# A change to a kernel

A Trainium2 kernel in Tile. Each change is traced through the code before it is run; then its result is given, and at the end why.

## The inputs

From the reference program:

~~~python
D_MODEL = 1024
BATCH = 1
SEQ = 512
DEPTH = 2
RET_HEADS = 4
RET_DK = 128
RET_DV = 256
RET_QK = RET_HEADS * RET_DK
RET_V = RET_HEADS * RET_DV
RET_CHUNK = 128
ROPE_BASE = 10000.0
SB_HEADS = 8
SB_DH = 64
SB_W = SB_HEADS * SB_DH
SB_BLOCK = 128
FF = ((8 * D_MODEL + 3 * 256 - 1) // (3 * 256)) * 256
NORM_EPS = 1e-6
IN_SPLITS = (RET_QK, RET_QK, RET_V, RET_V, SB_W, SB_W, SB_W, D_MODEL, D_MODEL)
IN_COLS = sum(IN_SPLITS)
kernel_name = "hybrid_retention_stickbreaking_gated"
_drawn_inputs = setup_inputs
def setup_inputs(seed: int = 0) -> dict:
    key = jax.random.key(seed)
    ks = jax.random.split(key, 10)
    f32 = jnp.float32
    def w(k, shape, fan_in):
        return jax.random.normal(k, shape, f32) * (fan_in ** -0.5)
    return {
        "x": jax.random.normal(ks[0], (BATCH, SEQ, D_MODEL), f32),
        "norm_mix": 1.0 + 0.02 * jax.random.normal(ks[1], (DEPTH, D_MODEL), f32),
        "w_in": w(ks[2], (DEPTH, D_MODEL, IN_COLS), D_MODEL),
        "w_ret_o": w(ks[3], (DEPTH, RET_V, D_MODEL), RET_V),
        "w_sb_o": w(ks[4], (DEPTH, SB_W, D_MODEL), SB_W),
        "w_out": w(ks[5], (DEPTH, D_MODEL, D_MODEL), D_MODEL),
        "norm_ffn": 1.0 + 0.02 * jax.random.normal(ks[6], (DEPTH, D_MODEL), f32),
        "w_gate_up": w(ks[7], (DEPTH, D_MODEL, 2 * FF), D_MODEL),
        "w_down": w(ks[8], (DEPTH, FF, D_MODEL), FF),
        "norm_final": 1.0 + 0.02 * jax.random.normal(ks[9], (D_MODEL,), f32),
    }
def setup_inputs(seed=0):
    import zlib
    import numpy as np
    out = dict(_drawn_inputs(seed))
    spreads = {}
    factors = {'norm_ffn': 2.759, 'norm_final': 2.853}
    for name, (base, spread) in spreads.items():
        noise = np.random.default_rng([zlib.crc32(name.encode()), seed]).standard_normal(out[name].shape)
        drawn = base * np.exp(spread * noise) if base else spread * noise
        out[name] = __import__('jax').numpy.asarray(drawn.astype(out[name].dtype))
    for name, factor in factors.items():
        out[name] = (out[name] * factor).astype(out[name].dtype)
    return out
~~~

## The kernel

This version passes the check below.

~~~python
from contextlib import ExitStack
import numpy as np
import concourse.bass as bass
import concourse.tile as tile
from concourse import mybir
from concourse._compat import with_exitstack
F32 = mybir.dt.float32
F32R = mybir.dt.float32r
I32 = mybir.dt.int32
BF16 = mybir.dt.bfloat16
AF = mybir.ActivationFunctionType
ALU = mybir.AluOpType
P = 128
D = 1024
T = 512
L = 2
KC = D // P
NT = T // P
RH, DK, DV = 4, 128, 256
SH, SD = 8, 64
FF = 2816
NF = FF // P
EPS = 1e-6
NEG = -1e30
ORDER = "S0 A0 B0 C0 S1 T0 U0+A1 V0+B1 C1 S2 T1 U1+A2 V1+B2 C2 S3 T2 U2+A3 V2+B3 C3 -0 T3 U3 V3"
WARM = 8
DOWN = [(0, 8), (8, 15), (15, 22)]
class Trunk:
    def __init__(self, ctx, tc):
        self.tc, self.nc = tc, tc.nc
        pool = lambda name, bufs, **k: ctx.enter_context(tc.tile_pool(name=name, bufs=bufs, **k))
        self.const = pool("const", 1)
        self.wp = pool("wp", 3)
        self.low = pool("low", 33)
        self.rawp = pool("rawp", 3)
        self.res = pool("res", 1)
        self.sm = pool("sm", 2)
        self.slots = pool("slots", 39)
        self.psg = pool("psg", 4, space=bass.MemoryType.PSUM)
        self.psa = pool("psa", 4, space=bass.MemoryType.PSUM)
    def unit(self, src, n=1024):
        nc = self.nc
        raw = self.rawp.tile([P, 1024], F32, name="raw", tag="raw")
        with self.tc.issue_after(self.last_load):
            nc.sync.dma_start(out=raw[:, :n], in_=src)
        hi = self.wp.tile([P, 1024], F32R, name="whi", tag="whi")
        self.last_hi = nc.scalar.activation(hi[:, :n], raw[:, :n], AF.Copy).ins
        lo = self.wp.tile([P, 1024], F32R, name="wlo", tag="wlo")
        nc.vector.tensor_tensor(out=lo[:, :n], in0=raw[:, :n], in1=hi[:, :n], op=ALU.subtract)
        return hi, lo
    def slot(self, name, dt=F32, low=False):
        return (self.low if low else self.slots).tile([P, T], dt, name=name, tag="low" if low else "slot")
    def bank(self):
        return self.psg.tile([P, T], F32, name="g", tag="g")
    def abank(self):
        return self.psa.tile([P, T], F32, name="a", tag="a")
    def mm3(self, out, ah, al, bh, bl, start, stop):
        mm = self.nc.tensor.matmul
        mm(out, lhsT=ah, rhs=bh, start=start, stop=False)
        mm(out, lhsT=ah, rhs=bl, start=False, stop=False)
        self.last_mm = mm(out, lhsT=al, rhs=bh, start=False, stop=stop).ins
    def feature_tile(self, src, xs, ps=None, first=True, last=True, off=0):
        n = len(xs)
        hi, lo = self.unit(src, n * P) if not isinstance(src, tuple) else src
        if ps is None:
            ps = self.bank()
        for c, (xh, xl) in enumerate(xs):
            s = slice(off + c * P, off + (c + 1) * P)
            self.mm3(ps, hi[:, s], lo[:, s], xh, xl, first and c == 0, last and c == n - 1)
        return ps
    def token_tiles(self, srcs, xs, beside):
        ps = [self.bank() for _ in range(NT)]
        for u, src in enumerate(srcs):
            hi, lo = self.unit(src)
            for t in range(NT):
                for c in range(2):
                    xh, xl = xs[2 * u + c]
                    ts, s = slice(t * P, (t + 1) * P), slice(c * T, (c + 1) * T)
                    first, last = u == 0 and c == 0, u == KC // 2 - 1 and c == 1
                    self.mm3_swapped(ps[t], xh[:, ts], xl[:, ts], hi[:, s], lo[:, s], first, last)
            if u < len(srcs) - 1:
                beside()
        return ps
    def mm3_swapped(self, out, ah, al, bh, bl, start, stop):
        mm = self.nc.tensor.matmul
        mm(out, lhsT=ah, rhs=bh, start=start, stop=False)
        mm(out, lhsT=al, rhs=bh, start=False, stop=False)
        mm(out, lhsT=ah, rhs=bl, start=False, stop=stop)
    def rsqrt(self, v, new, on_act=False):
        nc = self.nc
        a, y = new("rs_a"), new("rs_y")
        yi = y.bitcast(I32)
        nc.vector.tensor_single_scalar(out=yi, in_=v.bitcast(I32), scalar=1, op=ALU.logical_shift_right)
        nc.vector.tensor_scalar(out=yi, in0=yi, scalar1=-1, scalar2=0x5F3759DF, op0=ALU.mult, op1=ALU.add)
        for _ in range(3):
            if on_act:
                nc.scalar.activation(a, y, AF.Square)
            else:
                nc.vector.tensor_tensor(out=a, in0=y, in1=y, op=ALU.mult)
            nc.vector.scalar_tensor_tensor(out=a, in0=a, scalar=-0.5, in1=v, op0=ALU.mult, op1=ALU.mult)
            nc.vector.scalar_tensor_tensor(out=y, in0=a, scalar=1.5, in1=y, op0=ALU.add, op1=ALU.mult)
        return y
    def rms_rows(self, acc, width, on_act=True):
        ps = self.abank()
        for i, part in enumerate(self.split(acc, "acc")):
            self.nc.tensor.matmul(ps, lhsT=self.onesr, rhs=part, start=i == 0, stop=i == 1)
        v = self.slot("rs_v")
        self.nc.vector.tensor_scalar(out=v, in0=ps, scalar1=1.0 / width, scalar2=EPS, op0=ALU.mult, op1=ALU.add)
        return self.rsqrt(v, self.slot, on_act)
    def rms_tokens(self, accs, width, ts=range(NT)):
        n = len(ts)
        ps = self.bank()
        for j, t in enumerate(ts):
            for i, acc in enumerate(accs):
                self.nc.tensor.matmul(ps[:, j : j + 1], lhsT=acc[:, t * P : (t + 1) * P], rhs=self.ones[:, 0:1], start=i == 0, stop=i == len(accs) - 1)
        nc, new = self.nc, lambda name: self.sm.tile([P, NT], F32, name=name, tag=name)[:, :n]
        v, r, a, y = new("rs_v"), new("rs_r"), new("rs_a"), new("rs_y")
        nc.scalar.activation(r, ps[:, :n], AF.Sqrt, bias=self.eps, scale=1.0 / width)
        nc.vector.tensor_scalar(out=v, in0=ps[:, :n], scalar1=1.0 / width, scalar2=EPS, op0=ALU.mult, op1=ALU.add)
        nc.vector.reciprocal(y, r)
        nc.vector.tensor_tensor(out=a, in0=y, in1=y, op=ALU.mult)
        nc.vector.scalar_tensor_tensor(out=a, in0=a, scalar=-0.5, in1=v, op0=ALU.mult, op1=ALU.mult)
        nc.vector.scalar_tensor_tensor(out=y, in0=a, scalar=1.5, in1=y, op0=ALU.add, op1=ALU.mult)
        return y
    def start_norm(self, which):
        self.norm_col = which
        self.acc = None
        self.xs = []
    def feed(self, c, square=True, keep=lambda ins: ins):
        nc, x, g = self.nc, self.x[c], self.norms[:, self.norm_col * KC + c : self.norm_col * KC + c + 1]
        xh = self.slot("xh", F32R, True)
        self.last_feed = keep(nc.scalar.activation(xh, x, AF.Copy, scale=g)).ins
        xl = self.slot("xl", F32R, True)
        keep(nc.vector.scalar_tensor_tensor(out=xl, in0=x, scalar=g, in1=xh, op0=ALU.mult, op1=ALU.subtract))
        self.xs.append((xh, xl))
        if square:
            self.square(c)
    def load_start(self, xT, norms, wq):
        nc, keep = self.nc, self.tc.keep_in_program_order
        keep(nc.scalar.preload_act_table_set("natural_log_exp_and_others"))
        z, ps = self.sm.tile([P, T], BF16, name="zeros", tag="zeros", bufs=1), self.abank()
        nc.vector.memset(z, 0.0)
        for _ in range(WARM):
            nc.tensor.matmul(ps, lhsT=z[:, :P], rhs=z, start=True, stop=True)
        def load(t, src):
            self.last_load = keep(nc.sync.dma_start(out=t, in_=src)).ins
        def part(c, lo, hi):
            raw, (h, l), s = raws[c], self.first[c], slice(lo, hi)
            load(raw[:, s], wq[c][:, s])
            keep(nc.scalar.activation(h[:, s], raw[:, s], AF.Copy))
            keep(nc.vector.tensor_tensor(out=l[:, s], in0=raw[:, s], in1=h[:, s], op=ALU.subtract))
        self.first = [(self.slot("whi", F32R), self.slot("wlo", F32R)) for _ in range(KC)]
        raws = [self.slot("raw") for _ in range(KC)]
        self.start_norm(0)
        nc.scalar.dma_start(out=self.norms, in_=norms)
        part(0, 0, P)
        for c in range(KC):
            load(self.x[c], xT[c * P : (c + 1) * P, :])
            self.feed(c, square=False, keep=keep)
            if c == 0:
                part(0, P, T)
            if c < KC - 1:
                part(c + 1, 0, T)
        with self.tc.issue_after(self.last_feed):
            for c in range(KC):
                self.square(c)
    def first_tiles(self):
        ps = [self.bank() for _ in range(4)]
        for c, ((xh, xl), (hi, lo)) in enumerate(zip(self.xs, self.first)):
            for i in range(4):
                s = slice(i * P, (i + 1) * P)
                self.mm3(ps[i], hi[:, s], lo[:, s], xh, xl, c == 0, c == KC - 1)
        return ps
    def square(self, c):
        nc, x = self.nc, self.x[c]
        if self.acc is None:
            self.acc = self.sm.tile([P, T], F32, name="acc", tag="acc", bufs=1)
            nc.scalar.activation(self.acc, x, AF.Square)
        else:
            sq = self.sm.tile([P, T], F32, name="sq", tag="sq", bufs=2) if self.norm_col else self.slot("sq")
            self.last_square = nc.scalar.activation(sq, x, AF.Square).ins
            nc.gpsimd.tensor_tensor(out=self.acc, in0=self.acc, in1=sq, op=ALU.add)
    def split(self, src, name, low=False):
        nc = self.nc
        h, l = self.slot(name + "_h", F32R, low), self.slot(name + "_l", F32R, low)
        nc.scalar.activation(h, src, AF.Copy)
        nc.vector.tensor_tensor(out=l, in0=src, in1=h, op=ALU.subtract)
        return h, l
    def mixer(self, wf, wt, wsb, wro, wout, tabs, dec):
        nc, xs, slot = self.nc, self.xs, self.slot
        keys = []
        if self.first:
            first, banks = [], self.first_tiles()
            units = [self.unit(wf[12 + i]) for i in range(2)]
            with self.tc.issue_after(self.last_hi), self.tc.issue_after(self.last_square):
                for ps in banks:
                    first.append(slot("sq"))
                    copy = nc.scalar.activation(first[-1], ps, AF.Copy).ins
            keys = [self.feature_tile(units[0], xs)]
            with self.tc.issue_after(copy), self.tc.issue_after(self.last_mm):
                rb = self.rms_rows(self.acc, D, on_act=False)
            keys.append(self.feature_tile(units[1], xs))
        else:
            first = [self.feature_tile(wf[8], xs)]
            rb = self.rms_rows(self.acc, D)
        def scaled(u, name, ps=None):
            ps = ps or self.feature_tile(wf[u], xs)
            t = slot(name)
            self.last_scaled = nc.vector.tensor_tensor(out=t, in0=ps, in1=rb, op=ALU.mult).ins
            return t
        s_q, s_k = [], []
        def queries():
            for i in range(4):
                ps = first[i] if i < len(first) else self.feature_tile(wf[8 + i], xs)
                t = ps if self.first else slot("sq")
                nc.vector.scalar_tensor_tensor(out=t, in0=ps, scalar=SD**-0.5, in1=rb, op0=ALU.mult, op1=ALU.mult)
                s_q.append(t)
        if not self.first:
            queries()
        for i in range(4):
            s_k.append(scaled(12 + i, "sk", keys[i] if i < len(keys) else None))
        if self.first:
            with self.tc.issue_after(self.last_scaled):
                queries()
        self.first = None
        s_v = []
        cosr, sinr = slot("cosr"), slot("sinr")
        for i, t in enumerate((cosr, sinr)):
            nc.scalar.dma_start(out=t, in_=tabs[i])
            nc.vector.tensor_tensor(out=t, in0=t, in1=rb, op=ALU.mult)
        qk = {}
        def rope(which, pr):
            u = which * 4 + pr * 2
            a = self.feature_tile(wf[u], xs)
            beside()
            b = self.feature_tile(wf[u + 1], xs)
            t = [slot("rt") for _ in range(4)]
            for ti, (s, tab) in zip(t, ((a, cosr), (b, sinr), (a, sinr), (b, cosr))):
                nc.vector.tensor_tensor(out=ti, in0=s, in1=tab, op=ALU.mult)
            for j in range(2):
                dst, s = slot("qk"), slice(64 * j, 64 * j + 64)
                nc.vector.tensor_tensor(out=dst[0:64, :], in0=t[0][s, :], in1=t[1][s, :], op=ALU.subtract)
                nc.vector.tensor_tensor(out=dst[64:128, :], in0=t[2][s, :], in1=t[3][s, :], op=ALU.add)
                qk[which, 2 * pr + j] = dst
            beside()
        vc = {}
        def values(half):
            ps = self.token_tiles([wt[half * 4 + i] for i in range(4)], xs, beside)
            for t in range(NT):
                v, (h, l) = slot("v"), (slot("vc_h", F32R, True), slot("vc_l", F32R, True))
                vc[t, half] = h, l
                for j in range(2):
                    c = slice(j * DV, (j + 1) * DV)
                    s = self.sm.tile([P, 1], F32, name="vs", tag="vs")
                    nc.scalar.activation(v[:, c], ps[t][:, c], AF.Copy, scale=ytok[:, t : t + 1], accum_out=s)
                    m = self.sm.tile([P, 1], F32, name="vm", tag="vm")
                    nc.vector.tensor_single_scalar(out=m, in_=s, scalar=-1.0 / DV, op=ALU.mult)
                    nc.scalar.activation(h[:, c], v[:, c], AF.Identity, bias=m)
                    nc.vector.scalar_tensor_tensor(out=l[:, c], in0=v[:, c], scalar=m, in1=h[:, c], op0=ALU.add, op1=ALU.subtract)
        sbx = []
        if self.norm_col:
            self.tc.keep_in_program_order(nc.scalar.preload_act_table_set("natural_log_exp_and_others"))
        ops = {}
        def stacked(pr):
            q, k = s_q[pr], s_k[pr]
            ops[pr] = []
            for j in range(2):
                m, o = slice(64 * j, 64 * j + 64), slice(64 - 64 * j, 128 - 64 * j)
                qq, kk, kl = slot("qq", F32R), slot("kk", F32R), slot("kl", F32R)
                nc.scalar.activation(kk[m, :], k[m, :], AF.Copy)
                nc.scalar.activation(qq[m, :], q[m, :], AF.Copy)
                nc.vector.tensor_tensor(out=qq[o, :], in0=q[m, :], in1=qq[m, :], op=ALU.subtract)
                nc.scalar.activation(kk[o, :], k[m, :], AF.Copy)
                for r in (m, o):
                    nc.vector.tensor_tensor(out=kl[r, :], in0=k[m, :], in1=kk[m, :], op=ALU.subtract)
                ops[pr].append((qq, kk, kl))
        at, cx = {}, {}
        def stick_weights(pr, kind):
            for j in range(2):
                parts = {"A": [(3, 0)], "B": [(2, 0)], "C": [(1, 0), (0, 256)]}[kind]
                n = T if kind == "A" else T - P
                zb = self.abank()
                z = zb[:, :n]
                qq, kk, kl = ops[pr][j]
                for i, o in parts:
                    w, qs = (i + 1) * P, slice(i * P, (i + 1) * P)
                    u = max(w, 2 * P)
                    nc.tensor.matmul(zb[:, o : o + u], lhsT=qq[:, qs], rhs=kk[:, :u], start=True, stop=False, skip_group_check=True)
                    nc.tensor.matmul(zb[:, o : o + u], lhsT=qq[:, qs], rhs=kl[:, :u], start=False, stop=True, skip_group_check=True)
                    cx[pr, j, i] = (kind, j, o)
                w, s = slot("w")[:, :n], slot("z")[:, :n]
                nc.scalar.activation(w, z, AF.Abs)
                nc.scalar.activation(w, w, AF.Exp, scale=-1.0)
                nc.scalar.activation(w, w, AF.Ln, bias=1.0)
                nc.vector.scalar_tensor_tensor(out=w, in0=z, scalar=0.0, in1=w, op0=ALU.max, op1=ALU.add)
                for i, o in parts:
                    e = o + (i + 1) * P
                    keep = self.keep[:, T - (i + 1) * P :]
                    nc.vector.tensor_tensor_scan(out=s[:, o:e][:, ::-1], data0=keep[:, ::-1], data1=w[:, o:e][:, ::-1], initial=NEG, op0=ALU.mult, op1=ALU.subtract)
                nc.vector.tensor_tensor(out=s, in0=z, in1=s, op=ALU.add)
                self.last_exp = nc.scalar.activation(s, s, AF.Exp).ins
                at[pr, kind, j] = s
        place = {}
        def stick_turn(pr, second):
            groups = [("M", [(0, 2, 0), (1, 2, 256)]), ("L0", [(0, 1, 0), (0, 3, 384)]), ("L1", [(1, 1, 0), (1, 3, 384)]), ("K0", [(0, 0, 0)]), ("K1", [(1, 0, 0)])]
            for name, parts in groups[3:] if second else groups[:3]:
                ps, t = self.abank(), slot("at")
                for j, kb, o in parts:
                    for i in range(kb, NT):
                        kind, _, zo = cx[pr, j, i]
                        nc.tensor.transpose(out=ps[:, o + (i - kb) * P : o + (i - kb + 1) * P], in_=at[pr, kind, j][:, zo + kb * P : zo + (kb + 1) * P], identity=self.ident)
                    place[pr, j, kb] = t[:, o : o + (NT - kb) * P]
                if name[0] == "K":
                    nc.vector.tensor_copy(t, ps)
                else:
                    nc.scalar.activation(t, ps, AF.Copy)
        def stick_values(pr):
            o = self.abank()
            for kb in range(NT):
                for j in range(2):
                    h = 2 * pr + j
                    nc.tensor.matmul(o[64 * j : 64 * j + 64, kb * P :], lhsT=s_v[kb][:, h * SD : (h + 1) * SD], rhs=place[pr, j, kb], start=kb == 0, stop=kb == NT - 1)
            sbx.append(self.split(o, "sb"))
        ro, sqs = {}, []
        parts, ret = {}, {}
        def retention_split(h):
            parts[h] = [self.split(qk[i, h], "rqk") for i in range(2)]
        def retention_weights(h):
            q, k = qk[0, h], qk[1, h]
            (qh, ql), (kh, kl) = parts[h]
            at = ret[h] = []
            for j in range(NT):
                n, o = T - j * P, 0 if j < NT - 1 else P
                ps, ks = self.abank()[:, :n], slice(j * P, (j + 1) * P)
                if o:
                    nc.tensor.matmul(ps, lhsT=k[:, ks], rhs=q[:, j * P :], start=True, stop=True)
                else:
                    self.mm3(ps, kh[:, ks], kl[:, ks], qh[:, j * P :], ql[:, j * P :], True, True)
                a, ah, al = slot("sc"), slot("sc_h", F32R), slot("sc_l", F32R)
                nc.vector.tensor_tensor(out=a[:, o : o + n], in0=ps, in1=self.dec[h][:, :n], op=ALU.mult)
                if o:
                    nc.gpsimd.memset(a[:, :o], 0.0)
                ah, al, a = (t[:, : o + n] for t in (ah, al, a))
                nc.scalar.activation(ah, a, AF.Copy)
                nc.vector.tensor_tensor(out=al, in0=a, in1=ah, op=ALU.subtract)
                at.append((T - o - n, ah, al))
        def retention_values(h):
            sq2 = []
            for e in range(2):
                ps = self.abank()
                for j, (o, ah, al) in enumerate(ret[h]):
                    c = slice((h % 2) * DV + e * P, (h % 2) * DV + (e + 1) * P)
                    vh, vl = vc[j, h // 2]
                    self.mm3(ps[:, o:], vh[:, c], vl[:, c], ah, al, j == 0, j == NT - 1)
                o, s = slot("ro"), slot("rsq")
                nc.scalar.activation(o, ps, AF.Copy)
                nc.scalar.activation(s, ps, AF.Square)
                ro[2 * h + e] = o
                sq2.append(s)
            nc.gpsimd.tensor_tensor(out=sq2[0], in0=sq2[0], in1=sq2[1], op=ALU.add)
            sqs.append(sq2[0])
        def pieces():
            for steps in ORDER.split():
                for step in steps.split("+"):
                    kind, pr = step[0], int(step[1])
                    if kind == "S":
                        stacked(pr)
                    elif kind in "TU":
                        stick_turn(pr, kind == "U")
                    elif kind == "V":
                        stick_values(pr)
                    elif kind in "ABC":
                        stick_weights(pr, kind)
                yield
        ytok = self.sm.tile([P, NT], F32, name="ytok", tag="ytok")
        ps = self.abank()
        for t in range(NT):
            nc.tensor.transpose(out=ps[:, t * P : (t + 1) * P], in_=rb[:, t * P : (t + 1) * P], identity=self.ident)
        nc.vector.tensor_copy(ytok, ps[:, ::P])
        todo = pieces()
        beside = lambda: next(todo, None)
        ps = self.token_tiles([wt[8 + i] for i in range(4)], xs, beside)
        for t in range(NT):
            v = slot("sv")
            nc.scalar.activation(v, ps[t], AF.Copy, scale=ytok[:, t : t + 1])
            s_v.append(v)
        beside()
        for which in range(2):
            for pr in range(2):
                rope(which, pr)
        for half in range(2):
            values(half)
            beside()
        retention_split(0)
        self.dec = [slot("dec") for _ in range(RH)]
        for h in range(RH):
            nc.scalar.dma_start(out=self.dec[h], in_=dec[h])
        rg, rbh, retx = [], [], []
        def gate(j):
            s = slot("sig")
            with self.tc.issue_after(self.last_exp):
                nc.scalar.activation(s, rg[j], AF.Sigmoid)
            nc.vector.tensor_tensor(out=ro[j], in0=ro[j], in1=rg[j], op=ALU.mult)
            nc.vector.tensor_tensor(out=s, in0=s, in1=rbh[j // 2], op=ALU.mult)
            nc.vector.tensor_tensor(out=ro[j], in0=ro[j], in1=s, op=ALU.mult)
            retx.append(self.split(ro[j], "rt", True))
        for h in range(RH):
            rg.append(scaled(16 + 2 * h, "rg"))
            beside()
            retention_weights(h)
            if h:
                rbh.append(self.rms_rows(sqs[h - 1], DV))
            rg.append(scaled(17 + 2 * h, "rg"))
            beside()
            retention_values(h)
            if h < RH - 1:
                retention_split(h + 1)
        sbo = []
        def attention_out(i, us):
            t = scaled(32 + i, "gs")
            with self.tc.issue_after(self.last_exp):
                nc.scalar.activation(t, t, AF.Sigmoid)
            ps = self.feature_tile(us, sbx, off=(i % 2) * T)
            nc.vector.tensor_tensor(out=t, in0=ps, in1=t, op=ALU.mult)
            sbo.append(t)
        for i in range(8):
            if i % 2 == 0:
                us = self.unit(wsb[i // 2])
            attention_out(i, us)
            if i == 1:
                rbh.append(self.rms_rows(sqs[3], DV))
            gate(i)
        gr, mx = [], []
        for i in range(8):
            gr.append(scaled(24 + i, "gr"))
            nc.scalar.activation(gr[i], gr[i], AF.Sigmoid)
        for i in range(8):
            g = gr[i]
            ps = self.feature_tile(wro[i], retx)
            nc.vector.tensor_tensor(out=g, in0=ps, in1=g, op=ALU.mult)
            nc.vector.tensor_tensor(out=g, in0=g, in1=sbo[i], op=ALU.add)
            mx.append(self.split(g, "mx", True))
        for i in range(8):
            ps = self.feature_tile(wout[i], mx)
            nc.vector.tensor_tensor(out=self.x[i], in0=self.x[i], in1=ps, op=ALU.add)
            if i == 0:
                self.start_norm(self.norm_col + 1)
            self.feed(i)
    def ffn(self, wgu, wdn, last):
        nc, xs, slot = self.nc, self.xs, self.slot
        ax = []
        for f in range(NF):
            g = self.feature_tile(wgu[2 * f], xs)
            if f == 0:
                rb = self.rms_rows(self.acc, D)
            gs = slot("g")
            nc.vector.tensor_tensor(out=gs, in0=g, in1=rb, op=ALU.mult)
            nc.scalar.activation(gs, gs, AF.Silu)
            u = self.feature_tile(wgu[2 * f + 1], xs)
            us = slot("u")
            nc.vector.tensor_tensor(out=us, in0=u, in1=rb, op=ALU.mult)
            nc.vector.tensor_tensor(out=us, in0=us, in1=gs, op=ALU.mult)
            ax.append(self.split(us, "a", f < 8))
        if last:
            self.tc.keep_in_program_order(nc.scalar.preload_act_table_set("sqrt_and_others"))
        for i in range(KC - 1 if last else KC):
            ps = self.bank()
            for a, b in DOWN:
                self.feature_tile(wdn[i][:, a * P : b * P], ax[a:b], ps, a == 0, b == NF)
            nc.vector.tensor_tensor(out=self.x[i], in0=self.x[i], in1=ps, op=ALU.add)
            if i == 0:
                self.start_norm(self.norm_col + 1)
            if last:
                self.square(i)
                self.final_turn(i)
            else:
                self.feed(i)
        return ax
    def final_turn(self, c, lo=0, hi=T):
        nc = self.nc
        if c == 0:
            self.xt = [[self.slot("xt") for _ in range(2)] for _ in range(NT)]
        if c % 4 == 0:
            self.turned = [self.abank() for _ in range(NT)]
        xg = self.slot("xg")
        nc.scalar.activation(xg[:, lo:hi], self.x[c][:, lo:hi], AF.Copy, scale=self.norms[:, 4 * KC + c : 4 * KC + c + 1])
        for t in range(lo // P, hi // P):
            ps = self.turned[t]
            nc.tensor.transpose(out=ps[:, c % 4 * P : (c % 4 + 1) * P], in_=xg[:, t * P : (t + 1) * P], identity=self.ident)
            if c == 3:
                nc.vector.tensor_copy(self.xt[t][0], ps)
    def finish(self, wdn, ax, out):
        nc, c = self.nc, KC - 1
        units = [self.unit(wdn[c][:, a * P : b * P], (b - a) * P) for a, b in DOWN]
        for lo in (0, T // 2):
            hi = lo + T // 2
            ps = self.bank()[:, : T // 2]
            for (a, b), u in zip(DOWN, units):
                self.feature_tile(u, [(h[:, lo:hi], l[:, lo:hi]) for h, l in ax[a:b]], ps, a == 0, b == NF)
            x = self.x[c][:, lo:hi]
            nc.vector.tensor_tensor(out=x, in0=x, in1=ps, op=ALU.add)
            sq = self.slot("sq7")
            nc.scalar.activation(sq[:, lo:hi], x, AF.Square)
            self.final_turn(c, lo, hi)
            ts = range(lo // P, hi // P)
            y = self.rms_tokens([self.acc, sq], D, ts)
            for j, t in enumerate(ts):
                xt, rows = self.xt[t], slice(t * P, (t + 1) * P)
                nc.vector.tensor_scalar(out=xt[0], in0=xt[0], scalar1=y[:, j : j + 1], scalar2=None, op0=ALU.mult)
                nc.scalar.activation(xt[1], self.turned[t], AF.Copy, scale=y[:, j : j + 1])
                nc.sync.dma_start(out=out[rows, 0:T], in_=xt[0])
                nc.scalar.dma_start(out=out[rows, T:D], in_=xt[1])
    def run(self, xT, norms, tabs, dec, sqr, wq, wf, wt, wsb, wro, wout, wgu, wdn, out):
        nc = self.nc
        c = lambda shape, name, dt=F32: self.const.tile(shape, dt, name=name)
        self.norms = c([P, 5 * KC], "norms")
        self.x = [self.res.tile([P, T], F32, name=f"x{i}") for i in range(KC)]
        self.ident, self.ones = (c([P, P], n) for n in ("ident", "ones"))
        self.load_start(xT, norms, wq)
        for i, t in enumerate((self.ident, self.ones)):
            with self.tc.issue_after(self.last_load):
                nc.sync.dma_start(out=t, in_=sqr[i])
        self.onesr = c([P, P], "onesr", F32R)
        nc.vector.tensor_copy(self.onesr, self.ones)
        self.eps = c([P, 1], "eps")
        nc.gpsimd.memset(self.eps, EPS)
        self.keep = c([P, T], "keep", BF16)
        nc.gpsimd.memset(self.keep, 1.0)
        nc.gpsimd.affine_select(out=self.keep, in_=self.keep, pattern=[[-1, T]], base=T - P - 1, channel_multiplier=1, compare_op=ALU.not_equal, fill=0.0)
        for l in range(L):
            self.mixer(wf[l], wt[l], wsb[l], wro[l], wout[l], tabs, dec)
            ax = self.ffn(wgu[l], wdn[l], l == L - 1)
        self.finish(wdn[L - 1], ax, out)
@with_exitstack
def trunk(ctx, tc, *args):
    Trunk(ctx, tc).run(*args)
def _constants():
    half = DK // 2
    inv = np.float32(1.0) / (10000.0 ** (np.arange(half) / half)).astype(np.float32)
    ang = (inv[:, None] * np.arange(T, dtype=np.float32)[None, :]).astype(np.float64)
    tabs = np.stack([np.tile(f(ang), (2, 1)) for f in (np.cos, np.sin)])
    log_g = np.log1p(-np.exp2(-5.0 - np.arange(RH)))
    diff = np.arange(T)[None, :] - np.arange(P)[:, None]
    dec = np.exp(log_g[:, None, None] * np.maximum(diff, 0)[None]) * (diff >= 0)[None] * DK**-0.5
    sqr = np.stack([np.eye(P), np.ones((P, P))])
    return {k: np.ascontiguousarray(v.astype(np.float32)) for k, v in dict(tabs=tabs, dec=dec, sqr=sqr).items()}
def _columns(w, cols):
    k = w.shape[1] // P
    t = w[:, :, cols].reshape(L, k, P, -1, P)
    return np.ascontiguousarray(t.transpose(0, 3, 2, 1, 4)).reshape(L, -1, P, k * P)
def _rows(w, lo, n):
    t = w[:, :, lo : lo + n].reshape(L, KC // 2, 2, P, n // T, T)
    return np.ascontiguousarray(t.transpose(0, 4, 1, 3, 2, 5)).reshape(L, -1, P, 2 * T)
def kernel(**inputs):
    import concourse.bacc as bacc
    from concourse.bass_utils import run_bass_kernel_spmd
    a = {k: np.asarray(v) for k, v in inputs.items()}
    w_in, wgu = a["w_in"], a["w_gate_up"]
    rope = []
    for base in (0, RH * DK):
        for pr in range(2):
            for half in range(2):
                for h in (2 * pr, 2 * pr + 1):
                    rope += list(range(base + h * DK + half * 64, base + h * DK + half * 64 + 64))
    r = lambda lo, n: list(range(lo, lo + n))
    feat = rope + r(3072, 512) + r(3584, 512) + r(2048, 1024) + r(4608, 1024) + r(5632, 1024)
    gu = [c for f in range(NF) for base in (0, FF) for c in r(base + f * P, P)]
    norms = np.stack([a["norm_mix"][0], a["norm_ffn"][0], a["norm_mix"][1], a["norm_ffn"][1], a["norm_final"]])
    arrays = {
        "xT": np.ascontiguousarray(a["x"][0].T),
        "norms": np.ascontiguousarray(norms.reshape(5, KC, P).transpose(2, 0, 1)).reshape(P, 5 * KC),
        **_constants(),
        "wq": np.ascontiguousarray(w_in[0][:, 3072 : 3072 + T]).reshape(KC, P, T),
        "wf": _columns(w_in, feat),
        "wt": np.concatenate([_rows(w_in, 1024, 1024), _rows(w_in, 4096, 512)], 1),
        "wsb": np.ascontiguousarray(_columns(a["w_sb_o"], r(0, D)).reshape(L, 4, 2, P, T).transpose(0, 1, 3, 2, 4)).reshape(L, 4, P, 2 * T),
        "wro": _columns(a["w_ret_o"], r(0, D)),
        "wout": _columns(a["w_out"], r(0, D)),
        "wgu": _columns(wgu, gu),
        "wdn": _columns(a["w_down"], r(0, D)),
    }
    nc = bacc.Bacc("TRN2", target_bir_lowering=False, num_devices=1)
    args = [nc.dram_tensor(f"in_{k}", v.shape, F32, kind="ExternalInput").ap() for k, v in arrays.items()]
    args.append(nc.dram_tensor("out", (T, D), F32, kind="ExternalOutput").ap())
    with tile.TileContext(nc) as tc:
        trunk(tc, *args)
    res = run_bass_kernel_spmd(nc, [{f"in_{k}": v for k, v in arrays.items()}], core_ids=[0])
    return res.results[0]["out"][None]
~~~

## The check

Each version is built for the chip and then run in the instruction-level simulator with its race detector on. The run must end, and the outputs must be finite and agree with the reference within bounds. A version can fail by a data race, a semaphore race, a deadlock, NaN or inf, wrong values, a read of memory that it has not written, or a refusal by the build. The simulator fills memory that was never written with NaN and refuses most reads of bytes that still belong to an earlier tile. Tile gives a tile its slot at its first write; tiles of one tag take their slots in the order in which the code first writes them, while other ready work may be reordered; a deadlock over slots is found when the kernel is built.

## Change 1, to the kernel above

~~~diff
--- before.py
+++ after.py
@@ -24,7 +24,12 @@
 NEG = -1e30
 ORDER = "S0 A0 B0 C0 S1 T0 U0+A1 V0+B1 C1 S2 T1 U1+A2 V1+B2 C2 S3 T2 U2+A3 V2+B3 C3 -0 T3 U3 V3"
 WARM = 8
-DOWN = [(0, 8), (8, 15), (15, 22)]
+PLAIN = 5
+HALF = NF // 2
+EARLY = 7
+XLOW = 5
+A_LOW = list(range(PLAIN, HALF)) + [18, 19, 20, 21]
+L_LOW = [0, 1, 2] + A_LOW
 class Trunk:
     def __init__(self, ctx, tc):
         self.tc, self.nc = tc, tc.nc
@@ -446,36 +451,220 @@
             if i == 0:
                 self.start_norm(self.norm_col + 1)
             self.feed(i)
+    def add(self, out, a, b, op=ALU.add):
+        return self.tc.keep_in_program_order(self.nc.vector.tensor_tensor(out=out, in0=a, in1=b, op=op))
+    def act(self, out, a, f=AF.Copy):
+        return self.tc.keep_in_program_order(self.nc.scalar.activation(out, a, f))
+    def sub(self, out, a, b):
+        return self.add(out, a, b, ALU.subtract)
+    def raw_unit(self, src):
+        raw = self.rawp.tile([P, 1024], F32, name="raw", tag="raw")
+        self.nc.sync.dma_start(out=raw, in_=src)
+        return raw
+    def pair_weights(self, gate, up):
+        a, b = self.raw_unit(gate), self.raw_unit(up)
+        p, q = slice(0, T), slice(T, 2 * T)
+        wide = lambda: (self.wp.tile([P, 1024], F32R, name="whi", tag="whi"), self.wp.tile([P, 1024], F32R, name="wlo", tag="wlo"))
+        one = lambda n: (self.slot(n + "h", F32R), self.slot(n + "l", F32R))
+        w = {}
+        ah, al = wide()
+        self.act(ah, a)
+        yield w
+        s1 = self.slot("s1")
+        self.add(s1, b[:, p], b[:, q])
+        self.sub(al, a, ah)
+        w["A11"], w["A12"] = ((ah[:, s], al[:, s]) for s in (p, q))
+        h, l = w["A22"] = one("a22")
+        self.act(h, b[:, q])
+        h1, l1 = w["S1"] = one("s1")
+        self.act(h1, s1)
+        self.sub(l, b[:, q], h)
+        self.sub(b[:, p], a[:, p], b[:, p])
+        self.sub(b[:, q], a[:, p], s1)
+        bh, bl = wide()
+        self.act(bh, b)
+        self.add(a[:, q], a[:, q], b[:, q])
+        self.sub(l1, s1, h1)
+        self.sub(bl, b, bh)
+        w["S3"], w["S2"] = ((bh[:, s], bl[:, s]) for s in (p, q))
+        yield
+        h, l = w["S4"] = one("s4")
+        self.act(h, a[:, q])
+        self.sub(l, a[:, q], h)
+        yield
+    def pair_input(self, c, rb):
+        nc, tt = self.nc, self.nc.vector.tensor_tensor
+        h = T // 2
+        p, q = slice(0, h), slice(h, T)
+        b1, b2, u, v = (self.slot(n) for n in ("xn", "xn", "xu", "xv"))
+        for t, k in ((b1, c), (b2, c + 4)):
+            nc.vector.scalar_tensor_tensor(out=t, in0=self.x[k], scalar=self.norms[:, self.norm_col * KC + k : self.norm_col * KC + k + 1], in1=rb, op0=ALU.mult, op1=ALU.mult)
+        tt(out=u[:, p], in0=b1[:, q], in1=b1[:, p], op=ALU.subtract)
+        tt(out=u[:, q], in0=b2[:, q], in1=b1[:, q], op=ALU.subtract)
+        tt(out=v[:, p], in0=u[:, p], in1=b2[:, q], op=ALU.subtract)
+        tt(out=v[:, q], in0=b2[:, p], in1=v[:, p], op=ALU.add)
+        low = lambda: self.xlow.pop() if self.xlow else False
+        if c % 2 == 0:
+            l = low()
+            self.b11 = self.slot("xb_h", F32R, l), self.slot("xb_l", F32R, l)
+        s = slice(c % 2 * h, c % 2 * h + h)
+        hi, lo = (t[:, s] for t in self.b11)
+        nc.scalar.activation(hi, b1[:, p], AF.Copy)
+        tt(out=lo, in0=b1[:, p], in1=hi, op=ALU.subtract)
+        self.xf["B11"].append((hi, lo))
+        for t, names in ((b2, ("B21", "B22")), (u, ("T1", "T3")), (v, ("T2", "T4"))):
+            hi, lo = self.split(t, "xf", low())
+            for name, s in zip(names, (p, q)):
+                self.xf[name].append((hi[:, s], lo[:, s]))
+    def block(self, out, w, x, start):
+        hi, lo = w
+        for c, (xh, xl) in enumerate(self.xf[x]):
+            s = slice(c * P, (c + 1) * P)
+            for k, (l, r) in enumerate(((hi, xh), (lo, xh), (hi, xl))):
+                mm = self.nc.tensor.matmul(out, lhsT=l[:, s], rhs=r, start=start and c == 0 and k == 0, stop=c == 3 and k == 2, skip_group_check=True)
+                if c == 0 and k == 0:
+                    self.tc.keep_in_program_order(mm)
+    def activated(self, u, g, keep=lambda ins: ins):
+        f = len(self.ax)
+        a, hi = self.slot("a", F32, f in A_LOW), self.slot("a_h", F32R, f >= PLAIN)
+        keep(self.nc.vector.tensor_tensor(out=a, in0=u, in1=g, op=ALU.mult))
+        keep(self.nc.scalar.activation(hi, a, AF.Copy))
+        self.ax.append((hi, a))
+    def low_part(self, f):
+        hi, a = self.ax[f]
+        lo = self.slot("a_l", F32R, f in L_LOW)
+        self.sub(lo, a, hi)
+        self.ax[f] = hi, lo
+    def turn(self, prep=None):
+        if self.old:
+            x, zy, t, w = self.old
+            u3 = self.slot("u3")
+            self.act(u3[:, : T // 2], x[:, : T // 2])
+        first = next(prep) if prep else None
+        if self.done:
+            self.activated(*self.done, keep=self.tc.keep_in_program_order)
+        if self.old:
+            self.add(x[:, T // 2 :], zy[:, T // 2 :], u3[:, : T // 2])
+        self.open, self.old, self.done = self.old or self.open, None, None
+        return first
+    def last_products(self):
+        x, zy, t, w = self.open
+        self.block(x[:, : T // 2], w["A22"], "T4", False)
+        yield
+        self.block(zy[:, T // 2 :], w["S4"], "B22", False)
+        self.add(t, zy, t)
+        self.act(t, t, AF.Silu)
+        self.done, self.open = (x, t), None
+        yield
+    def step(self, w, prep, other=lambda: None):
+        p, q = slice(0, T // 2), slice(T // 2, T)
+        nxt = self.turn(prep)
+        behind = self.last_products() if self.open else iter(())
+        x, zy, t = self.bank(), self.abank(), self.slot("pu")
+        self.block(x[:, p], w["A11"], "B11", True)
+        self.act(t[:, p], x[:, p])
+        self.block(zy[:, p], w["A12"], "B21", True)
+        if prep:
+            next(prep)
+        else:
+            other()
+        next(behind, None)
+        self.block(x[:, p], w["S2"], "T2", False)
+        self.act(t[:, q], x[:, p])
+        self.block(zy[:, q], w["S1"], "T1", True)
+        if prep:
+            next(prep)
+        next(behind, None)
+        self.block(x[:, p], w["S3"], "T3", False)
+        self.old = x, zy, t, w
+        return nxt
     def ffn(self, wgu, wdn, last):
         nc, xs, slot = self.nc, self.xs, self.slot
-        ax = []
-        for f in range(NF):
+        self.ax, self.xf, self.xlow = [], {n: [] for n in ("B11", "B21", "B22", "T1", "T2", "T3", "T4")}, XLOW * [True]
+        self.old = self.open = self.done = None
+        weights = lambda f: self.pair_weights(wgu[2 * f], wgu[2 * f + 1])
+        for f in range(PLAIN):
             g = self.feature_tile(wgu[2 * f], xs)
             if f == 0:
                 rb = self.rms_rows(self.acc, D)
+            if f == PLAIN - 1:
+                prep = weights(PLAIN)
+                w = next(prep)
             gs = slot("g")
             nc.vector.tensor_tensor(out=gs, in0=g, in1=rb, op=ALU.mult)
             nc.scalar.activation(gs, gs, AF.Silu)
             u = self.feature_tile(wgu[2 * f + 1], xs)
+            if f == PLAIN - 1:
+                next(prep), next(prep)
             us = slot("u")
             nc.vector.tensor_tensor(out=us, in0=u, in1=rb, op=ALU.mult)
-            nc.vector.tensor_tensor(out=us, in0=us, in1=gs, op=ALU.mult)
-            ax.append(self.split(us, "a", f < 8))
+            self.activated(us, gs)
+            if f < 4:
+                self.pair_input(f, rb)
+        for half in range(2):
+            def lows():
+                self.units = self.down_units(wdn, half, 0)
+                for k in range(EARLY):
+                    self.low_part(half * HALF + k)
+            end = (HALF, NF - 1)[half]
+            for f in range(PLAIN if half == 0 else HALF + 1, end):
+                w = self.step(w, weights(f + 1))
+            self.step(w, None, lows)
+            self.turn()
+            if half == 0:
+                w = self.down(wdn, 0, range(KC), lambda: weights(HALF + 1))
         if last:
             self.tc.keep_in_program_order(nc.scalar.preload_act_table_set("sqrt_and_others"))
-        for i in range(KC - 1 if last else KC):
+        self.down(wdn, 1, range(KC - 1 if last else KC), None, last)
+    def down_units(self, wdn, half, i):
+        f0 = half * HALF
+        return [(a, b, self.unit(wdn[i][:, a * P : b * P], (b - a) * P)) for a, b in ((f0, f0 + 6), (f0 + 6, f0 + HALF))]
+    def down(self, wdn, half, tiles, weights, last=False):
+        nc, f0 = self.nc, half * HALF
+        f1 = f0 + HALF
+        for i in tiles:
             ps = self.bank()
-            for a, b in DOWN:
-                self.feature_tile(wdn[i][:, a * P : b * P], ax[a:b], ps, a == 0, b == NF)
+            units = self.down_units(wdn, half, i) if i else self.units
+            if i == 0:
+                behind = self.last_products() if half else iter(())
+                mm, where = nc.tensor.matmul, {f: (u, slice((f - a) * P, (f - a + 1) * P)) for a, b, u in units for f in range(a, b)}
+                def high(f):
+                    u, s = where[f]
+                    for k in range(2):
+                        mm(ps, lhsT=u[k][:, s], rhs=self.ax[f][0], start=f == f0 and k == 0, stop=False)
+                def low(f):
+                    u, s = where[f]
+                    mm(ps, lhsT=u[0][:, s], rhs=self.ax[f][1], start=False, stop=f == f1 - 1)
+                for f in range(f0 + EARLY, f1 - 1):
+                    self.low_part(f)
+                for f in range(f0, f1 - 1):
+                    if f in (f0 + 4, f0 + 6):
+                        next(behind, None)
+                    high(f)
+                if half:
+                    self.activated(*self.done, keep=self.tc.keep_in_program_order)
+                    self.done = None
+                for f in range(f0, f1 - 1):
+                    low(f)
+                self.low_part(f1 - 1)
+                high(f1 - 1)
+                low(f1 - 1)
+            else:
+                if weights and i == tiles[-1]:
+                    prep = weights()
+                    w = next(prep)
+                    next(prep), next(prep)
+                for a, b, u in units:
+                    self.feature_tile(u, self.ax[a:b], ps, a == f0, b == f1)
             nc.vector.tensor_tensor(out=self.x[i], in0=self.x[i], in1=ps, op=ALU.add)
-            if i == 0:
+            if half and i == 0:
                 self.start_norm(self.norm_col + 1)
-            if last:
+            if half and last:
                 self.square(i)
                 self.final_turn(i)
-            else:
+            elif half:
                 self.feed(i)
-        return ax
+        return w if weights else None
     def final_turn(self, c, lo=0, hi=T):
         nc = self.nc
         if c == 0:
@@ -489,14 +678,14 @@
             nc.tensor.transpose(out=ps[:, c % 4 * P : (c % 4 + 1) * P], in_=xg[:, t * P : (t + 1) * P], identity=self.ident)
             if c == 3:
                 nc.vector.tensor_copy(self.xt[t][0], ps)
-    def finish(self, wdn, ax, out):
+    def finish(self, wdn, out):
         nc, c = self.nc, KC - 1
-        units = [self.unit(wdn[c][:, a * P : b * P], (b - a) * P) for a, b in DOWN]
+        units = self.down_units(wdn, 1, c)
         for lo in (0, T // 2):
             hi = lo + T // 2
             ps = self.bank()[:, : T // 2]
-            for (a, b), u in zip(DOWN, units):
-                self.feature_tile(u, [(h[:, lo:hi], l[:, lo:hi]) for h, l in ax[a:b]], ps, a == 0, b == NF)
+            for a, b, u in units:
+                self.feature_tile(u, [(h[:, lo:hi], l[:, lo:hi]) for h, l in self.ax[a:b]], ps, a == HALF, b == NF)
             x = self.x[c][:, lo:hi]
             nc.vector.tensor_tensor(out=x, in0=x, in1=ps, op=ALU.add)
             sq = self.slot("sq7")
@@ -529,8 +718,8 @@
         nc.gpsimd.affine_select(out=self.keep, in_=self.keep, pattern=[[-1, T]], base=T - P - 1, channel_multiplier=1, compare_op=ALU.not_equal, fill=0.0)
         for l in range(L):
             self.mixer(wf[l], wt[l], wsb[l], wro[l], wout[l], tabs, dec)
-            ax = self.ffn(wgu[l], wdn[l], l == L - 1)
-        self.finish(wdn[L - 1], ax, out)
+            self.ffn(wgu[l], wdn[l], l == L - 1)
+        self.finish(wdn[L - 1], out)
 @with_exitstack
 def trunk(ctx, tc, *args):
     Trunk(ctx, tc).run(*args)
~~~

### Trace

1. The diff, in order.
   - Constants: `DOWN` goes; `PLAIN = 5`, `HALF = 11`, `EARLY = 7`, `XLOW = 5`, `A_LOW` and `L_LOW` arrive. Pool sizes are untouched: `slots` 39, `low` 33, `wp` 3 per tag, `rawp` 3.
   - `add`, `act`, `sub`: Vector and Scalar operations kept in program order.
   - `raw_unit`, `pair_weights`: a generator with three yields; tags `raw`, `whi`, `wlo`, `slot`.
   - `pair_input`: splits the normalised input into seven block lists; tags `slot` and `low`.
   - `block`, `turn`, `last_products`, `step`: half-bank PSUM products in `x` (tag `g`) and `zy` (tag `a`).
   - `activated`, `low_part`: `a`, `a_h`, `a_l` in `slot` or `low`.
   - `ffn`, `down_units`, `down`, `finish`: two halves of eleven tiles each.

2. Is the algebra right? With A11, A12 from the gate weights and A21, A22 from the up weights, `s1` is A21+A22. `b[:, p]` becomes A11-A21, `b[:, q]` becomes A11-`s1`, and `a[:, q]` becomes A12 plus that. On the input, `u` holds B12-B11 and B22-B12, and `v[:, p]` is `u[:, p]`-B22. `v[:, q]` is B21 plus `v[:, p]`. "S2" and "T2" are both negated, so their product keeps its sign; "T4" is negated, so `A22`·`T4` subtracts, as C21 requires. `t` collects C11 and C12 (gate), and `x` collects C21 and C22 (up). The values are right.

3. Do the PSUM bits hold? The Trainium skill's PSUM page states that a starting matmul clears the written bits of the whole 2 KiB bank on its quadrants, but not the data. In `zy`, the start of `S1`·`T1` on the right half clears the left half's bits. The left half gets no later matmul, only a Vector read. `S4`·`B22` adds on the right half, whose bits `S1`·`T1` set. In `x` there is one start; the Vector write of `x[:, T // 2:]` is never accumulated onto. This closes.

4. Do the generators and list indices line up? `step(f)` runs f = 5..10 with `weights(f + 1)`, then 11 without. Each prep gets three `next` calls, so `S4` exists before `last_products` reads it. After step 11 and the extra `turn()`, `ax` holds 0..10, and tile 11 stays in `open` across `down`. Half 1 runs 12..20, then 21, whose last products run inside `down` and whose `activated` precedes `low_part(21)`. `lows` touches 0..6 and 11..17, all already appended. No missing name.

5. Wide weight tiles: at step f, `whi` holds two tiles of f, and the third slot takes `ah` of f+1. `bh` of f+1 is written after the `A12` block of f, which releases `ah` of f. Three suffice.

6. `low` pool: `xs` holds 16 and `XLOW = 5` pairs add 10, giving 26 of 33 in the plain part. Late in half 0, with `xs` gone, it is 10 + 12 + 3 plus a transient, near 26. In half 1 it is 10 + 11 + 4 plus a transient. It never fills; seven slots stay idle in the plain part.

7. That raises the question of what `slots` must carry. `pair_input` makes 4, 3, 4, 3 pairs for c = 0..3, fourteen in all. Five go to `low`: four at c = 0 and one at c = 1. Nine pairs, 18 tiles, go to `slots`. They feed `self.xf`, which `block` reads at every step up to tile 21, so none is freed during half 0's steps.

8. Plain tiles f = 0..4: `f in A_LOW` is false and `f >= PLAIN` is false, so `a` and `a_h` both take `slots`: 10 tiles. `a` is last read by `low_part` and `a_h` by `down`, both from step 11 on. Weights of tile 5 keep `a22`, `s1` and `s4` pairs, 6 tiles. At f = 4 the peak is at most `rb` 1, eight older `ax` tiles, 18, 6, `gs`, `us` and the new pair: 37 of 39. This part gets through. Afterwards `rb`, `gs` and `us` are freed, leaving 34.

9. Step 5: `t` makes 35. `next(prep)` for tile 6 first writes the temporary `s1`, `a22h`, `s1h`, `a22l`, `s1l` in that order: 36, 37, 38, 39, and a fortieth. At best, the fortieth can wait for `S1`·`T1` of tile 5 to release its two tiles, if Tensor work may run ahead of the Vector instruction. Whether program order across engines permits that is not printed, so the strongest claim is left to the next step.

10. Step 6, taking the favourable case. Tile 5's `S1` pair and the temporary `s1` are gone, and tile 6's `S4` pair has been written. Live in `slots`: `ax` 10, `xf` 18, tile 5's `a22` 2 and `s4` 2, its `t` 1, and tile 6's six. The sum is 39, the whole tag. `turn` now does `u3 = self.slot("u3")` and `self.act(u3[:, : T // 2], x[:, : T // 2])`, the fortieth.

11. Can anything free a slot before `u3` is written?
    - Tile 5's `a22` is released by `self.block(x[:, : T // 2], w["A22"], "T4", False)`. That overwrites the `x` half that `u3` must read first, so it waits on `u3`.
    - Its `s4` is released by a block on `zy[:, T // 2:]`, which must follow the `add` that reads `zy` together with `u3`.
    - Its `t` is read last in `activated`, after both.
    - Tile 6's `S1` and `S4` are read only in later products. Its `S1`·`T1` block comes after the writes of `t` for tile 6, and that tile is requested from the same tag after `u3`. Tiles of a tag are first written in code order, so it cannot go ahead.
    - `xf` and `ax` need steps up to 11 and beyond.
    Every holder depends, directly or through slot order, on `u3`. The cycle is closed.

12. One possible escape is that `S1`·`T1` of tile 6 writes `zy`, a PSUM bank, and does not itself read tile 6's `t`. However, its Tensor block is kept behind `S2`·`T2`, which overwrites `x[:, p]` after `self.act(t[:, p], x[:, p])` has read it. That read writes `t`, which is queued for a slot behind `u3`. No escape remains.

13. Forecast: operands are legal, the sums are right and PSUM flags hold. The certain fault is slot exhaustion of the `slot` tag at step 6, with 39 live tiles and a fortieth needed to release any. Step 9 may stall even earlier for the same reason. The build's slot allocation is expected to find the deadlock.

Verdict before the run: it deadlocks (chance of passing: 4 in 100).

### Result

The version deadlocked.

~~~text
DeadlockException: Deadlock detected!
Tile u3_4535 (needed by I-4536, InstActivation from kernel.py::457) is waiting for a slot of tag 'slot' of pool 'slots' (bufs=39); all of that tag's slots are held by a22h_4416, a22h_4479, a22l_4417, a22l_4480, a_4024, a_4121, a_4216, a_4313, a_4437, a_h_4025, a_h_4122, a_h_4217, a_h_4314, a_h_4438, pu_4450, s1h_4482, s1l_4483, s4h_4431, s4h_4519, s4l_4432, s4l_4520, xb_h_4230, xb_l_4231, xf_h_4141, xf_h_4145, xf_h_4234, xf_h_4238, xf_h_4242, xf_h_4329, xf_h_4333, xf_h_4337, xf_l_4142, xf_l_4146, xf_l_4235, xf_l_4239, xf_l_4243, xf_l_4330, xf_l_4334, xf_l_4338.
Tile raw_4662 (needed by I-4663, InstDMACopy from kernel.py::462) is waiting for a slot of tag 'raw' (without tag= or offset=, a tile's tag is its name) of pool 'rawp' (bufs=3); all of that tag's slots are held by raw_4537, raw_4539, raw_4660.
If the tiles on a line above must be live at the same time, raise bufs= for their tag or give some of them another tag.
  line 774, in kernel: with tile.TileContext(nc) as tc:
~~~

## Trying a fix

Steps 10 and 11 found this: `u3_4535` is step 6's fortieth `slot` tile behind the 39 listed holders, eighteen of them `xb`/`xf`. The stalled `raw_4662` request likely follows. `XLOW = 5` left step 6's seven `low` slots idle; three more pairs belong there.

~~~diff
--- before.py
+++ after.py
@@ -28,5 +28,5 @@
 HALF = NF // 2
 EARLY = 7
-XLOW = 5
+XLOW = 8
 A_LOW = list(range(PLAIN, HALF)) + [18, 19, 20, 21]
 L_LOW = [0, 1, 2] + A_LOW
~~~

Six of the eighteen input tiles leave `slots`, so `u3` in step 6 is the thirty-fourth. Later, with the finished `pu` still live, it is the thirty-fifth, and the next weights peak at 39. `low` reaches 16 + 16 = 32 in the plain part and 32 late in each half, under 33. No space is added. A second stall among `raw`, `whi` or `wlo` tiles around `down`, or a numeric fault, could still be hidden. Chance of passing: 85 in 100.

The patched version passed the check.

The run confirms that the deadlock is gone and that nothing hid behind it; the patched version was not run on a chip. The patch cures the fault for the check and gives up no part of the change; it takes spare room in `low`. The forecast's "32 late in each half" holds for the first half; in the second, `low` stays below that, because the input tiles are released before tile 21's `a` is written.

## Why change 1 failed

The deciding rule, that tiles of one tag are first written in code order, is given with the check. Once every slot of a tag is held, the next tile can be placed only if some holder's last reader depends neither on that tile nor on one requested after it. Before the change, `ffn` had no long-lived input blocks in `slots` and no `u3`, so this cycle did not exist.

On a chip. The build stops while the instructions are being ordered, so no program exists and nothing reaches a chip.

The trace in hindsight. The forecast was right. Steps 10 and 11 decide it: their 39 live tiles and the fortieth, `u3`, agree with the message, and the cycle is the true cause.

Step 11 says that the `A22` block "overwrites the `x` half", and step 12 says the same of `S2`·`T2`. Both pass start False, so they add to the half; they must still follow the copy, so the conclusion stands.

Step 9 left open whether the stall comes at step 5; the message shows tile 6's `s1l_4483` already placed, so that fortieth was obtained. The stuck `raw` line was not foreseen. It is gone with the `slot` shortage in the patched version, which fits its being a consequence. The counts 18 and 34 in steps 7 and 8 hold. Step 6's sum for the second half of `low` is not of tiles live together: tile 21's `a` and `a_h` are written only after the ten input tiles are released. Its finding that `low` never fills stands.

To carry over. When long-lived operands are put in a shared Tile tag, count the live tiles at each first write of a software-pipelined step, and check whether every holder's last reader depends on the tile still waiting or on one of the tag that is requested after it.
